# A change to a kernel

A Trainium2 kernel in raw Bass. Each change is traced through the code before it is run; then its result is given, and at the end why.

## The inputs

From the reference program:

~~~python
D_MODEL = 1024
BATCH = 1
SEQ = 512
DEPTH = 2
GRID_W = 64
ROPE_THETA = 10000.0
ATTN_HEADS = 8
ATTN_KV_HEADS = 2
ATTN_HEAD_DIM = 64
ATTN_WIDTH = ATTN_HEADS * ATTN_HEAD_DIM
KV_WIDTH = ATTN_KV_HEADS * ATTN_HEAD_DIM
Q_BLOCK = 128
CONV_CH = D_MODEL - ATTN_WIDTH
CONV_WIDTH = 31
CONV_PAD = CONV_WIDTH // 2
L0_IN = ATTN_WIDTH + 2 * KV_WIDTH + 2 * CONV_CH
RET_HEADS = 4
RET_KEY_DIM = D_MODEL // RET_HEADS
RET_VAL_DIM = 2 * RET_KEY_DIM
RET_QK_WIDTH = RET_HEADS * RET_KEY_DIM
RET_V_WIDTH = RET_HEADS * RET_VAL_DIM
L1_IN = 2 * RET_QK_WIDTH + 2 * RET_V_WIDTH
RET_CHUNK = 128
FFN_HIDDEN = -(-8 * D_MODEL // (3 * 256)) * 256
DEEPNORM_ALPHA = (2 * DEPTH) ** 0.25
DEEPNORM_BETA = (8 * DEPTH) ** -0.25
LN_EPS = 1e-5
RMS_EPS = 1e-6
kernel_name = 'hybrid_attn_conv_retention_encoder'
_drawn_inputs = setup_inputs
def setup_inputs(seed: int = 0) -> dict:
    key = jax.random.key(seed)
    ks = iter(jax.random.split(key, 40))
    def normal(shape, scale):
        return jax.random.normal(next(ks), shape, jnp.float32) * scale
    def gain(n):
        return 1.0 + normal((n,), 0.02)
    base_decay = jnp.asarray(np.log(1.0 - 2.0 ** (-5.0 - np.arange(RET_HEADS))), jnp.float32)
    d = D_MODEL
    inp = {}
    inp['x'] = normal((BATCH, SEQ, d), 1.0)
    inp['l0_w_in'] = normal((d, L0_IN), d ** -0.5)
    inp['l0_q_norm_g'] = gain(ATTN_HEAD_DIM)
    inp['l0_k_norm_g'] = gain(ATTN_HEAD_DIM)
    inp['l0_dw_w'] = normal((CONV_WIDTH, CONV_CH), CONV_WIDTH ** -0.5)
    inp['l0_dw_b'] = normal((CONV_CH,), 0.02)
    inp['l0_conv_norm_g'] = gain(CONV_CH)
    inp['l0_conv_norm_b'] = normal((CONV_CH,), 0.02)
    inp['l0_w_out'] = normal((ATTN_WIDTH + CONV_CH, d), (ATTN_WIDTH + CONV_CH) ** -0.5 * DEEPNORM_BETA)
    inp['l0_ln_mix_g'] = gain(d)
    inp['l0_ln_mix_b'] = normal((d,), 0.02)
    inp['l0_ffn_w_gate'] = normal((d, FFN_HIDDEN), d ** -0.5)
    inp['l0_ffn_w_up'] = normal((d, FFN_HIDDEN), d ** -0.5)
    inp['l0_ffn_w_down'] = normal((FFN_HIDDEN, d), FFN_HIDDEN ** -0.5 * DEEPNORM_BETA)
    inp['l0_ln_ffn_g'] = gain(d)
    inp['l0_ln_ffn_b'] = normal((d,), 0.02)
    inp['l1_w_in'] = normal((d, L1_IN), d ** -0.5)
    inp['l1_log_decay_fwd'] = base_decay * (1.0 + normal((RET_HEADS,), 0.05))
    inp['l1_log_decay_bwd'] = base_decay * (1.0 + normal((RET_HEADS,), 0.05))
    inp['l1_ret_norm_g'] = gain(RET_V_WIDTH)
    inp['l1_w_out'] = normal((RET_V_WIDTH, d), RET_V_WIDTH ** -0.5 * DEEPNORM_BETA)
    inp['l1_ln_mix_g'] = gain(d)
    inp['l1_ln_mix_b'] = normal((d,), 0.02)
    inp['l1_ffn_w_gate'] = normal((d, FFN_HIDDEN), d ** -0.5)
    inp['l1_ffn_w_up'] = normal((d, FFN_HIDDEN), d ** -0.5)
    inp['l1_ffn_w_down'] = normal((FFN_HIDDEN, d), FFN_HIDDEN ** -0.5 * DEEPNORM_BETA)
    inp['l1_ln_ffn_g'] = gain(d)
    inp['l1_ln_ffn_b'] = normal((d,), 0.02)
    return inp
def setup_inputs(seed=0):
    import zlib
    import numpy as np
    out = dict(_drawn_inputs(seed))
    spreads = {}
    factors = {'l0_q_norm_g': 8.0,
     'l0_k_norm_g': 8.0,
     'l0_dw_b': 8.0,
     'l0_conv_norm_g': 8.0,
     'l0_conv_norm_b': 8.0,
     'l1_ret_norm_g': 23.91,
     'l1_ln_mix_g': 2.69,
     'l1_ln_mix_b': 2.761,
     'l1_ln_ffn_g': 7.813,
     'l1_ln_ffn_b': 8.713}
    for name, (base, spread) in spreads.items():
        noise = np.random.default_rng([zlib.crc32(name.encode()), seed]).standard_normal(out[name].shape)
        drawn = base * np.exp(spread * noise) if base else spread * noise
        out[name] = __import__('jax').numpy.asarray(drawn.astype(out[name].dtype))
    for name, factor in factors.items():
        out[name] = (out[name] * factor).astype(out[name].dtype)
    return out
~~~

## The kernel

This version passes the check below. Parts that the changes do not touch are left out, as marked.

~~~python
from contextlib import ExitStack
import numpy as np
import concourse.bass as bass
from concourse import mybir
ALU = mybir.AluOpType
ACT = mybir.ActivationFunctionType
AX = mybir.AxisListType
F32 = mybir.dt.float32
F32R = mybir.dt.float32r
P = 128
SEQ = 512
D = 1024
TT = SEQ // P
KD = D // P
N = 512
HIDDEN = 2816
NH = HIDDEN // P
CHUNK = 2048
ALPHA = 4.0 ** 0.25
LN_EPS, RMS_EPS = 1e-5, 1e-6
# ... lines 21 to 23 left out
CT = 4
TAPS = 31
PAD = TAPS // 2
RH, RK, RV = 4, 256, 512
SPAN = 2 * SEQ - P
C_GLU = (0, 5)
# ... lines 30 to 32 left out
C_FFN0 = 11
C_DOWN0 = C_FFN0 + NH
C_RET = C_DOWN0 + NH // 2
C_OUT1 = C_RET + 6 * RH
C_FFN1 = C_OUT1 + 8
# ... lines 38 to 40 left out
SIDE_A, SIDE_B = (0, 1, 4, 5), (2, 3, 6, 7)
# ... lines 42 to 44 left out
BATCH = 4
# ... lines 46 to 53 left out
def build_encoder(nc, ins, out):
    ctx = ExitStack()
    with ctx:
        top = [-(-nc.sbuf_base // 32) * 32]
        def place(name, shape, dt, at=None):
            size = 4 * int(np.prod(shape[1:]))
            offset = top[0] if at is None else at
            if at is None:
                top[0] += -(-size // 32) * 32
            return nc.alloc_sbuf_tensor_at(name, shape, dt, offset=offset)
        x_tok = place("x_tok", [P, TT, D], F32)
        xt_at = top[0]
        xT_hi = place("xT_hi", [P, KD, SEQ], F32R)
        xT_lo = place("xT_lo", [P, KD, SEQ], F32R)
        raw = [place(f"raw{s}", [P, CHUNK], F32) for s in range(2)]
        w_hi = [place(f"w_hi{s}", [P, CHUNK], F32R) for s in range(2)]
# ... lines 70 to 75 stand in the diff
        qk_gain = place("qk_gain", [P, 2, HD], F32)
        rope0 = place("rope0", [P, TT, 2, HD // 2], F32)
        decay = place("decay", [P, 2, RH], F32)
        ret_gain = place("ret_gain", [P, RH * RV // P], F32)
# ... lines 80 to 85 stand in the diff
        q_ms = place("q_ms", [P, TT, HEADS], F32)
        q_scale = place("q_scale", [P, TT, HEADS], F32)
# ... lines 88 to 96 left out
        KB = 1024
# ... lines 98 to 115 left out
        z_hi = place("z_hi", [P, SEQ + 2 * PAD], F32R, xt_at + 24 * KB)
        z_lo = place("z_lo", [P, SEQ + 2 * PAD], F32R, xt_at + 28 * KB)
        zpad = place("zpad", [P, CT, SEQ + 2 * PAD], F32, work + 80 * KB)
# ... lines 119 to 140 left out
        ps = ctx.enter_context(nc.psum_tensor("ps", [P, 8, N], F32))
        def f32(ap):
            return ap.bitcast(F32)
        def sem(name):
            return ctx.enter_context(nc.semaphore(name))
# ... lines 146 to 150 left out
        out_landed = sem("out_landed")
        hi_made = sem("hi_made")
        lo_made = sem("lo_made")
        seam_lo_made = sem("seam_lo_made")
# ... lines 155 to 157 left out
        dve_own = sem("dve_own")
        stats_seen = sem("stats_seen")
# ... lines 160 to 165 stand in the diff
        resid_read = sem("resid_read")
        gate_read = sem("gate_read")
        up_read = sem("up_read")
# ... lines 169 to 171 left out
        z_made = sem("z_made")
# ... lines 173 to 179 left out
        z_hi_made = sem("z_hi_made")
        z_lo_made = sem("z_lo_made")
# ... lines 182 to 192 left out
        pool_own = sem("pool_own")
# ... lines 194 to 197 left out
        kT_lo_made = sem("kT_lo_made")
# ... lines 199 to 236 left out
        g_read = sem("g_read")
# ... lines 238 to 257 left out
        class Chunk:
            def __init__(self, first, turn=0, stride=2):
                self.s = first % 2
                self.first = first
                self.c = first + stride * turn
                self.nth = first // 2 + stride // 2 * turn
                self.lo = self.c + 1 - 2 * sum(first >= seam for seam in SEAMS)
        def wait_split(eng, c):
            for n, seam in enumerate(SEAMS):
                if seam <= c < seam + 2:
                    eng.wait_ge(seam_lo_made, 2 * n + c - seam + 1)
                    return
            eng.wait_ge(lo_made, Chunk(c).lo)
# ... lines 271 to 278 left out
        def make_hi(act, ch):
            act.wait_ge(raw_landed[ch.s], 16 * ch.nth + 16)
            if ch.first >= 2:
                act.wait_ge(chunk_used, ch.c - 1)
            act.activation(w_hi[ch.s][:], raw[ch.s][:], ACT.Copy).then_inc(hi_made, 1)
        def make_lo(eng, ch, made=lo_made):
            eng.wait_ge(hi_made, ch.c + 1)
            eng.tensor_tensor(w_lo[ch.s][:], raw[ch.s][:], f32(w_hi[ch.s][:]), ALU.subtract)\
               .then_inc(made, 1)
# ... lines 288 to 291 left out
        def _(sp):
# ... lines 293 to 295 left out
            for t in range(TT):
                sp.dma_start(x_tok[:, t, :], ins["x"][0, t * P:(t + 1) * P, :]).then_inc(x_landed[t], 16)
# ... lines 298 to 306 left out
            def norm_params(d, name):
                sp.dma_start(ln_gb[:, 0, :], ins[f"{name}_g"].partition_broadcast(P)).then_inc(gb_landed, 16)
                sp.dma_start(ln_gb[:, 1, :], ins[f"{name}_b"].partition_broadcast(P)).then_inc(gb_landed, 16)
            def ffn_loads(layer, c_ffn, c_down):
                for i in range(2):
                    for k, w in enumerate((gate_w[layer], up_w[layer])):
                        load(sp, Chunk(c_ffn + 2 * i + k), w[:, :, i * 256:i * 256 + 256])
                with sp.Fori(2, NH // 2) as i:
                    load(sp, Chunk(c_ffn, i), gate_w[layer][:, :, bass.ds(i * 256, 256)], looped=True)
# ... lines 316 to 322 stand in the diff
            norm_params(0, "l0_ln_mix")
# ... lines 324 to 330 stand in the diff
                    for c in range(2):
                        load(sp, Chunk(C_RET + c + 6 * h), W1[:, :, D * c + RK * h:D * c + RK * h + 256])
                for c in range(4):
                    col = 2 * D + RH * RV * (c // 2) + RV * h
                    load(sp, Chunk(C_RET + 2 + c + 6 * h), W1[:, 4 * (c % 2):4 * (c % 2) + 4, col:col + RV])
            for j in range(8):
                if j == 2:
                    sp.wait_ge(rot_made, 4 * RH)
                    norm_params(2, "l1_ln_mix")
                kt, col = 4 * (j % 4), N * (j // 4)
# ... lines 341 to 349 stand in the diff
            def mine(instruction):
                own[0] += 1
                instruction.then_inc(pool_own, 1)
                pool.wait_ge(pool_own, own[0])
            mine(nc.gpsimd.memset(ident[:], 0.0))
            mine(nc.gpsimd.affine_select(out=ident[:], in_=ident[:], compare_op=ALU.not_equal, fill=1.0,
                                         base=0, pattern=[[-1, P]], channel_multiplier=1))
            mine(nc.gpsimd.memset(minus_one[:], -1.0))
            nc.gpsimd.memset(minus_half[:], -0.5).then_inc(consts_made, 1)
            nc.gpsimd.memset(zpad[:], 0.0).then_inc(consts_made, 1)
# ... lines 360 to 362 left out
            for x in range(2):
                for out_half, (a, b) in enumerate(((0, 1), (1, 0))):
                    for in_half, table in enumerate((a, b)):
                        dims = slice(HD // 2 * in_half, HD // 2 * (in_half + 1))
# ... lines 367 to 375 stand in the diff
                    pool.wait_ge(part_tapped, n + 2)
                    if n:
                        pool.wait_ge(part_added, n)
                    nc.gpsimd.tensor_tensor(acc[:, 1, :], acc[:, 1, :], tap_part[:, n % 4, :], ALU.add)\
# ... lines 380 to 396 left out
            def diagonals(b):
                first, count = BATCH * b, min(BATCH, TAPS - BATCH * b)
# ... lines 399 to 424 left out
            def divide_outputs(n):
# ... lines 426 to 431 left out
                mine(nc.gpsimd.tensor_tensor(o, o_raw[n % 2][:, :, 0, :], o_raw[n % 2][:, :, 1, :], ALU.add))
                nc.gpsimd.tensor_tensor(o, o, row_inv[:, steps].unsqueeze(2).broadcast_to([P, GROUP, HD]), ALU.mult)\
                    .then_inc(o_divided, 1)
            for s in range(STEPS):
# ... lines 436 to 451 stand in the diff
            mine(nc.gpsimd.tensor_tensor(behind[:], ahead[:], mask[:], ALU.subtract))
            base = own[0]
            with pool.Fori(0, RH) as h:
# ... lines 455 to 459 left out
                pool.wait_ge(pool_own, base + 2 * h + 2)
                nc.gpsimd.tensor_tensor(mask[:], mask[:], mask_b[:], ALU.add).then_inc(exponent_made, 1)
                for t in range(TT):
# ... lines 463 to 471 stand in the diff
                             (qk_gain[:, 0, :], ins["l0_q_norm_g"].partition_broadcast(P)),
# ... lines 473 to 477 left out
            def xT_tile_hi(stage, t):
                for half in range(2):
                    n = 8 * stage + 2 * t + half
                    act.wait_ge(turned, n + 1)
                    nc.scalar.activation(xT_hi[:, 4 * half:4 * half + 4, t * P:(t + 1) * P],
                                         ps[:, t + 4 * half, :].rearrange("p (k c) -> p k c", c=P), ACT.Copy)\
                        .then_inc(xT_hi_made, 1)
# ... lines 485 to 490 left out
            def tap_products(count):
                ct = 1
                for k in range(tapped[0], min(tapped[0] + count, TAPS)):
                    tap = conv_par[:, ct, k:k + 1]
                    if k == 0:
                        act.wait_ge(par_landed, 16 * 6)
                        act.wait_ge(z_made, ct + 1)
                        nc.scalar.activation(acc[:, ct, :], zpad[:, ct, k:k + SEQ], ACT.Identity, scale=tap,
                                             bias=conv_par[:, ct, TAPS:TAPS + 1]).then_inc(part_tapped, 1)
# ... lines 500 to 517 left out
            def q_tile_hi(t):
                act.wait_ge(q_in_psum, t + 1)
                nc.scalar.activation(qT_hi[:, t, :, :], ps[:, SIDE_A[t], :].rearrange("p (j c) -> p j c", c=P), ACT.Copy)\
                    .then_inc(qT_hi_made, 1)
# ... lines 522 to 524 left out
            for t in range(TT):
                act.wait_ge(part_made, PM_KV + t + 1) if t < TT - 1 else act.wait_ge(chunk_used, C_KV + 1)
                nc.scalar.activation(k_sq[:, t, :], ps[:, SIDE_B[t], 0:KV * HD], ACT.Square).then_inc(k_sq_made, 1)
                nc.scalar.activation(v_parts[:, t, :, 0, :], ps[:, SIDE_B[t], KV * HD:2 * KV * HD].rearrange("p (g d) -> p g d", d=HD),
                                     ACT.Copy).then_inc(v_hi_made, 1)
# ... lines 530 to 532 left out
            for g in range(KV):
                act.wait_ge(k_in_psum, g + 1)
                for side in range(2):
                    rows = slice(HD * side, HD * side + HD)
                    nc.scalar.activation(kT_hi[rows, g, side, :], ps[rows, K_BANKS[g], :], ACT.Copy).then_inc(kT_hi_made, 1)
            tap_products(6)
            for t in range(TT):
                act.wait_ge(part_made, PM_Q + t + 1) if t < TT - 1 else act.wait_ge(chunk_used, C_Q + 2)
                nc.scalar.activation(q_sq[:, t, :], ps[:, SIDE_A[t], :], ACT.Square).then_inc(q_sq_made, 1)
                if t == 0:
                    make_hi(act, Chunk(C_GLU[1] + 1))
            tap_products(3)
            tap_products(5)
# ... lines 546 to 557 stand in the diff
                    act.wait_ge(max_made, s + 1)
                    if s >= 3:
# ... lines 560 to 565 stand in the diff
                    if u >= 3:
                        act.wait_ge(head_done, u - 2)
                    nc.scalar.activation(probT_hi[:, u % 3, :], ps[:, TURN_BANKS[u % 2], :], ACT.Copy)\
# ... lines 569 to 589 left out
                if s >= CONV_TO_FEATURES:
                    ct = s - CONV_TO_FEATURES
                    act.wait_ge(conv_back, ct + 1)
                    nc.scalar.activation(swished[:, ct, :], ps[:, BACK_BANKS[ct], :], ACT.Silu,
                                         bias=conv_par[:, ct, TAPS + 2:TAPS + 3],
                                         scale=conv_par[:, ct, TAPS + 1:TAPS + 2]).then_inc(silu_made, 1)
                    act.wait_ge(silu_made, ct + 1)
                    nc.scalar.activation(catT_hi[:, 4 + ct, :], swished[:, ct, :], ACT.Copy).then_inc(swish_hi_made, 1)
            def copy_outputs(n):
# ... lines 599 to 601 left out
                nc.scalar.activation(o_raw[n % 2][:], ps[:, OUT_BANKS[n % 2], :].rearrange("p (h c d) -> p h c d", c=2, d=HD),
                                     ACT.Copy).then_inc(o_copied, 1)
            def output_hi(t):
                act.wait_ge(o_turned, t + 1)
                nc.scalar.activation(catT_hi[:, 0:4, t * P:(t + 1) * P], ps[:, SPARE, :].rearrange("p (j c) -> p j c", c=P),
                                     ACT.Copy).then_inc(att_hi_made, 1)
            for s in range(LAST_STEP):
# ... lines 609 to 624 stand in the diff
                            act.wait_ge(part_made, pm + 2 * i + 1)
                        else:
                            make_hi(act, Chunk(c_ffn + 2, i))
                            act.wait_ge(chunk_used, c_ffn + 2 * i + 1)
                        act.wait_ge(up_read, f0 + 2 * i + m + 1)
                        nc.scalar.activation(tmp[m][:], ps[:, m, :], ACT.Silu).then_inc(gate_read, 1)
                    for m in range(2):
                        act.wait_ge(up_read, f0 + 2 * i + m + 3)
                        nc.scalar.activation(hT_hi[:, bass.ds(2 * i + m, 1), :], tmp[2 + m][:].unsqueeze(1), ACT.Copy)\
                            .then_inc(h_hi_made, 1)
                    make_hi(act, Chunk(c_ffn + 3, i))
                for j in range(NH // 2 - 2):
# ... lines 637 to 646 stand in the diff
                    for half in range(2):
                        act.wait_ge(rot_made, 4 * h + 2 * x + half + 1)
                        nc.scalar.activation(dst[:, half, :], tmp[2 + half][:], ACT.Copy).then_inc(rot_hi, 1)
# ... lines 650 to 654 left out
                for t in range(TT):
                    if t < TT - 1:
                        act.wait_ge(part_made, PM_RET + 8 * h + 2 + t + 1)
                    else:
                        act.wait_ge(chunk_used, C_RET + 6 * h + 4)
                    nc.scalar.activation(rv_hi[:, t, :], ps[:, SIDE_B[t], :], ACT.Copy).then_inc(rv_hi_made, 1)
                make_hi(act, Chunk(C_RET + 5, h, 6))
                for kt in range(TT):
# ... lines 663 to 665 left out
                    nc.scalar.activation(sT_hi[:, kt % 2, :], tmp[kt % 2][:], ACT.Copy).then_inc(sT_hi_made, 1)
                make_hi(act, Chunk(C_RET + 6, h, 6))
                for t in range(TT):
                    if t < TT - 1:
                        act.wait_ge(part_made, PM_RET + 8 * h + 5 + t + 1)
                    else:
                        act.wait_ge(chunk_used, C_RET + 6 * h + 6)
# ... lines 673 to 676 left out
                    nc.scalar.activation(tmp[2 + t % 2][:], ps[:, SIDE_A[t], :], ACT.Silu).then_inc(g_read, 1)
                make_hi(act, Chunk(C_RET + 7, h, 6))
            for q in range(32):
# ... lines 680 to 686 left out
                nc.scalar.activation(yT_hi[:, q % 8, :], ps[:, y_bank(q), :], ACT.Copy,
# ... lines 688 to 695 stand in the diff
                n, per_turn, turn = 0, 0, 0
                def value(self):
                    return self.n + self.per_turn * self.turn if self.per_turn else self.n
            own = Own()
            def mine(instruction, wait=True):
                instruction.then_inc(dve_own, 1)
                own.n += 1
                if wait:
                    dve.wait_ge(dve_own, own.value())
            def xT_tile_lo(stage, t):
                for half in range(2):
                    n = 8 * stage + 2 * t + half
                    dve.wait_ge(xT_hi_made, n + 1)
                    spot = (slice(None), slice(4 * half, 4 * half + 4), slice(t * P, (t + 1) * P))
                    nc.vector.tensor_tensor(xT_lo[spot], ps[:, t + 4 * half, :].rearrange("p (k c) -> p k c", c=P),
                                            f32(xT_hi[spot]), ALU.subtract).then_inc(xT_lo_made, 1)
            taps = [(ct, k) for ct in (0, 2) for k in range(TAPS)]
            tapped = [0]
            def conv(count):
                for ct, k in taps[tapped[0]:tapped[0] + count]:
                    if k == 0:
                        dve.wait_ge(par_landed, 16 * 6)
                        dve.wait_ge(z_made, ct + 1)
# ... lines 719 to 755 left out
            def q_tile_lo(t):
                dve.wait_ge(qT_hi_made, t + 1)
                nc.vector.tensor_tensor(qT_lo[:, t, :, :], ps[:, SIDE_A[t], :].rearrange("p (j c) -> p j c", c=P),
                                        f32(qT_hi[:, t, :, :]), ALU.subtract).then_inc(qT_lo_made, 1)
# ... lines 760 to 772 left out
            for g in range(KV):
                for side in range(2):
                    rows = slice(HD * side, HD * side + HD)
                    dve.wait_ge(kT_hi_made, 2 * g + side + 1)
                    nc.vector.tensor_tensor(kT_lo[rows, g, side, :], ps[rows, K_BANKS[g], :], f32(kT_hi[rows, g, side, :]),
                                            ALU.subtract).then_inc(kT_lo_made, 1)
            conv(7)
            for t in range(TT):
                dve.wait_ge(q_sq_made, t + 1)
                rope_tile(t, 0, SIDE_A[t], HEADS, q_roped[:, t, :], q_roped_made)
                mine(nc.vector.tensor_reduce(q_ms[:, t, :], q_sq[:, t, :].rearrange("p (h d) -> p h d", d=HD), AX.X, ALU.add))
                nc.vector.tensor_scalar(q_ms[:, t, :], q_ms[:, t, :], HD * RMS_EPS, None, ALU.add).then_inc(q_ms_made, 1)
# ... lines 785 to 797 stand in the diff
                    if h == 0:
                        dve.wait_ge(q_scale_made, t + 1)
                    dve.wait_ge(scores_made, s + 1)
# ... lines 801 to 806 stand in the diff
                    nc.vector.tensor_tensor(probT_lo[:, u % 3, :], ps[:, TURN_BANKS[u % 2], :], f32(probT_hi[:, u % 3, :]),
                                            ALU.subtract).then_inc(probT_lo_made, 1)
# ... lines 809 to 813 left out
                if s - 1 in CONV_TO_TOKENS:
                    t = CONV_TO_TOKENS.index(s - 1)
                    dve.wait_ge(conv_rstd, t + 1)
                    nc.vector.tensor_scalar(conv_norm[:, t, :], ps[:, CONV_BANK, :], moments[:, t, 0:1], rstd[:, t:t + 1],
                                            ALU.subtract, ALU.mult).then_inc(conv_normed, 1)
# ... lines 819 to 825 left out
            def variance(t, halves, made, eps):
                for i, x in enumerate(halves):
                    mine(nc.vector.bn_stats(stats[:, t, i, :], x), wait=(i == len(halves) - 1))
                if own.per_turn:
                    dve.sem_inc(stats_seen, 1)
                mine(nc.vector.bn_aggr(moments[:, t, :], stats[:, t, 0:len(halves), :]))
                nc.vector.tensor_scalar(var_eps[:, t:t + 1], moments[:, t, 1:2], eps, None, ALU.add).then_inc(made, 1)
            def output_lo(t):
                dve.wait_ge(att_hi_made, t + 1)
                nc.vector.tensor_tensor(catT_lo[:, 0:4, t * P:(t + 1) * P], ps[:, SPARE, :].rearrange("p (j c) -> p j c", c=P),
                                        f32(catT_hi[:, 0:4, t * P:(t + 1) * P]), ALU.subtract).then_inc(att_lo_made, 1)
            for s in range(LAST_STEP):
                attention_step(s)
# ... lines 839 to 874 stand in the diff
                        if m == 0:
# ... lines 876 to 878 left out
                        dve.wait_ge(gate_read, f0 + 2 * i + m + 3)
                        nc.vector.tensor_tensor(tmp[2 + m][:], tmp[m][:], ps[:, SIDE_A[2 + m], :], ALU.mult)\
                            .then_inc(up_read, 1)
                        dve.wait_ge(h_hi_made, h0 + 2 * i + m + 1)
                        nc.vector.tensor_tensor(hT_lo[:, bass.ds(2 * i + m, 1), :], tmp[2 + m][:].unsqueeze(1),
                                                f32(hT_hi[:, bass.ds(2 * i + m, 1), :]), ALU.subtract)\
                            .then_inc(h_lo_made, 1)
# ... lines 886 to 891 stand in the diff
            dve.sem_inc(ret_masked, FREE)
            dve.sem_inc(o_normed, FREE)
# ... lines 894 to 896 left out
            with dve.Fori(0, RH) as h:
                own.per_turn, own.turn = 16, h
                cos, sin = rope1[:, 0, :], rope1[:, 1, :]
                for x, hi, lo in ((0, rq_hi, rq_lo), (1, rk_hi, rk_lo)):
                    make_lo(dve, Chunk(C_RET + 2 + x, h, 6))
                    dve.wait_ge(chunk_used, C_RET + 6 * h + x + 1)
                    x1, x2 = ps[:, SIDE_A[2 * x], :], ps[:, SIDE_A[2 * x + 1], :]
                    for half, op in ((0, ALU.subtract), (1, ALU.add)):
                        mine(nc.vector.tensor_tensor(tmp[0][:], (cos, sin)[half], x1, ALU.mult), wait=False)
# ... lines 906 to 939 left out
                for t in range(TT):
                    dve.wait_ge(o_rstd, 4 * h + t + 1)
                    nc.vector.tensor_scalar(y_tok[:, t, bass.ds(h * RV, RV)], ps[:, SIDE_B[t], :], moments[:, t, 0:1],
                                            rstd[:, t:t + 1], ALU.subtract, ALU.mult).then_inc(o_normed, 1)
                make_lo(dve, Chunk(C_RET + 6, h, 6))
                for t in range(TT):
                    dve.wait_ge(g_read, 4 * h + t + 1 + FREE)
                    dve.wait_ge(o_normed, 4 * h + t + 1 + FREE)
                    y = y_tok[:, t, bass.ds(h * RV, RV)]
                    nc.vector.tensor_tensor(y, y, tmp[2 + t % 2][:], ALU.mult).then_inc(y_made, 1)
# ... lines 950 to 953 left out
            for q in range(32):
                kt, bank = q % 16, y_bank(q)
                dve.wait_ge(yT_hi_made, q + 1)
                nc.vector.scalar_tensor_tensor(yT_lo[:, q % 8, :], ps[:, bank, :], ret_gain[:, kt:kt + 1],
                                               f32(yT_hi[:, q % 8, :]), ALU.mult, ALU.subtract).then_inc(yT_lo_made, 1)
                if q % 4 == 3 and 7 <= q < 28:
                    make_lo(dve, Chunk(C_OUT1 + (q - 7) // 4 + 2))
# ... lines 961 to 969 stand in the diff
        @block.tensor
        def _(pe):
            def product(dst, a, b, start, stop):
                nc.tensor.matmul(dst, a[0], b[0], start=start, stop=False)
                nc.tensor.matmul(dst, a[0], b[1], start=False, stop=False)
# ... lines 975 to 982 stand in the diff
                    last.then_inc(turned, 1)
            def feature_tiles(ch, banks, bank_free, tokens=slice(0, SEQ), final=True):
                hi, lo = weights(ch, KD)
                for m in range(2):
                    bank_free(m)
                    cols = slice(m * P, (m + 1) * P)
                    for k in range(KD):
                        last = product(ps[:, banks[m], tokens], (hi[:, k, cols], lo[:, k, cols]),
# ... lines 991 to 997 stand in the diff
                        if half == 0:
                            split(j)
# ... lines 1000 to 1005 stand in the diff
                    hi, lo = weights(ch, rows)
# ... lines 1007 to 1020 left out
            def out_projection(c, n, sT, ready, stage, order, before_tiles):
                def part(ch, k, row, t):
                    hi, lo = weights(ch, 2)
# ... lines 1024 to 1045 left out
                for j, t in TAIL:
                    if t == 0:
                        wait_split(pe, c + n - 2 + j)
                        for k in range(2):
                            ready(2 * (n - 2 + j) + k)
                    for k in range(2):
                        last = part(Chunk(c + n - 2 + j), k, 2 * (n - 2 + j) + k, t)
                    if t == TT - 1:
# ... lines 1054 to 1065 stand in the diff
                turn(0, t)
            first_tiles(0, [Chunk(0), Chunk(1)], lambda j: wait_split(pe, j), lambda j, m: None)
            token_tiles([Chunk(C_KV)], SIDE_B, KD, 256, lambda t: None)
# ... lines 1069 to 1076 left out
            token_tiles([Chunk(C_Q), Chunk(C_Q + 1)], SIDE_A, 4, N, lambda t: pe.wait_ge(z_made, 2) if t == 0 else None,
                        k_transposes)
            def q_transposes(t):
                pe.wait_ge(q_roped_made, 2 * t + 2)
                for j in range(4):
                    last = nc.tensor.transpose(ps[:, SIDE_A[t], j * P:(j + 1) * P], q_roped[:, t, j * P:(j + 1) * P], ident[:])
                last.then_inc(q_in_psum, 1)
            wait_split(pe, C_GLU[1])
            feature_tiles(Chunk(C_GLU[1]), SIDE_B[0:2], lambda m: None)
# ... lines 1086 to 1094 stand in the diff
                    if s < 2:
                        pe.wait_ge(qT_lo_made, s + 1)
# ... lines 1097 to 1102 left out
                if 0 <= u < STEPS:
# ... lines 1104 to 1106 left out
                    if u == 1:
                        pe.wait_ge(z_made, 4)
# ... lines 1109 to 1178 left out
                           lambda row: pe.wait_ge(swish_lo_made, row - 3) if row >= 4 else None, 1,
                           ((0, 1), (2,), (3,)), before_tiles)
# ... lines 1181 to 1187 stand in the diff
                        pe.wait_ge(lo_made, ch.lo)
                        feature_tiles(ch, SIDE_A[2 * j:2 * j + 2], lambda m: pe.wait_ge(read, f0 + 2 * i + m + 1))
                out_projection(c_down, NH // 2, (hT_hi, hT_lo), lambda row: pe.wait_ge(h_lo_made, h0 + row + 1), stage,
# ... lines 1191 to 1202 stand in the diff
                for kt in range(TT):
                    for half in range(2):
# ... lines 1205 to 1208 left out
                for kt in range(TT):
                    pe.wait_ge(sT_lo_made, 4 * h + kt + 1)
                    for t in range(TT):
                        tok = slice(t * P, (t + 1) * P)
                        last = product(ps[:, SIDE_B[t], :], (sT_hi[:, kt % 2, tok], sT_lo[:, kt % 2, tok]),
                                       (rv_hi[:, kt, :], rv_lo[:, kt, :]), kt == 0, kt == TT - 1)
                        if kt == TT - 1:
                            last.then_inc(o_made, 1)
# ... lines 1217 to 1222 stand in the diff
                elif q == 2:
                    pe.wait_ge(g_read, 4 * RH + FREE)
                if q < RH * TT and q % TT == 0:
                    pe.wait_ge(y_made, 4 * (q // TT + 1))
                if q == 20:
                    pe.wait_ge(resid_read, TT)
# ... lines 1229 to 1234 left out
            def y_part(q, t):
                ch, k, tok = Chunk(C_OUT1 + q // 4), q % 4, slice(t * P, (t + 1) * P)
                hi, lo = weights(ch, 4)
# ... lines 1238 to 1256 left out
            for j, t in TAIL:
                if t == 0:
                    wait_split(pe, C_FFN1 - 2 + j)
                    pe.wait_ge(yT_lo_made, 28 + 4 * j)
                for q in range(24 + 4 * j, 28 + 4 * j):
                    last = y_part(q, t)
                if t == TT - 1:
# ... lines 1264 to 1271 stand in the diff
    row, col = (t // GRID_W).astype(np.float32), (t % GRID_W).astype(np.float32)
    def angles(head_dim):
# ... lines 1274 to 1306 left out
~~~

## The check

Each version is built for the chip and then run in the instruction-level simulator with its race detector on. The run must end, and the outputs must be finite and agree with the reference within bounds. A version can fail by a data race, a semaphore race, a deadlock, NaN or inf, wrong values, a read of memory that it has not written, or a refusal by the build. The simulator fills memory that was never written with NaN and refuses most reads of bytes that still belong to an earlier tile.

## Change 1, to the kernel above

~~~diff
--- before.py
+++ after.py
@@ -70,6 +70,7 @@
         w_lo = [place(f"w_lo{s}", [P, CHUNK], F32R) for s in range(2)]
         gb_at = top[0]
         ln_gb = place("ln_gb", [P, 2, D], F32)
+        tmp_at = top[0]
         tmp = [place(f"tmp{i}", [P, N], F32) for i in range(4)]
         ident = place("ident", [P, P], F32)
         conv_par = place("conv_par", [P, CT, TAPS + 3], F32)
@@ -80,6 +81,10 @@
         minus_half = place("minus_half", [P, 16], F32)
         minus_one = place("minus_one", [P, GROUP], F32)
         stats = place("stats", [P, TT, 2, 6], F32)
+        squares = place("squares", [P, D], F32, tmp_at)
+        x_sum = place("x_sum", [P, TT, 2], F32)
+        x_mean = place("x_mean", [P, TT], F32)
+        minus_mean = place("minus_mean", [P, TT], F32)
         moments = place("moments", [P, TT, 2], F32)
         var_eps = place("var_eps", [P, TT], F32)
         rstd = place("rstd", [P, TT], F32)
@@ -160,6 +165,7 @@
         turned = sem("turned")
         xT_hi_made = sem("xT_hi_made")
         xT_lo_made = sem("xT_lo_made")
+        mean_made = sem("mean_made")
         var_made = sem("var_made")
         rstd_made = sem("rstd_made")
         x_normed = sem("x_normed")
@@ -316,7 +322,7 @@
                     load(sp, Chunk(c_ffn + 1, i), up_w[layer][:, :, bass.ds(i * 256, 256)], looped=True)
                 for j in range(NH // 2):
                     if j == 2:
-                        sp.wait_ge(x_normed, 4 * (2 * layer + 1))
+                        sp.wait_ge(x_normed, 8 * (2 * layer + 1))
                         norm_params(2 * layer + 1, f"l{layer}_ln_ffn")
                     load(sp, Chunk(c_down + j), down_w[layer][:, 2 * j:2 * j + 2, :])
             sp.wait_ge(conv_turned, TT)
@@ -324,7 +330,7 @@
             ffn_loads(0, C_FFN0, C_DOWN0)
             for c in range(2):
                 load(sp, Chunk(C_RET + c), W1[:, :, D * c:D * c + 256])
-            sp.wait_ge(x_normed, 4 * 2)
+            sp.wait_ge(x_normed, 8 * 2)
             sp.dma_start(rope1[:], ins["rope1"]).then_inc(rope1_landed, 16)
             for h in range(RH):
                 if h:
@@ -341,9 +347,11 @@
                 load(sp, Chunk(C_OUT1 + j), WO1[:, kt:kt + 4, col:col + N])
             ffn_loads(1, C_FFN1, C_DOWN1)
             for t in range(TT):
-                sp.wait_ge(x_normed, 4 * 3 + t + 1)
-                sp.dma_start(out[0, t * P:(t + 1) * P, :], x_tok[:, t, :]).then_inc(out_landed, 16)
-            sp.wait_ge(out_landed, 16 * TT)
+                for half in range(2):
+                    sp.wait_ge(x_normed, 8 * 3 + 2 * t + half + 1)
+                    sp.dma_start(out[0, t * P:(t + 1) * P, N * half:N * half + N], x_tok[:, t, N * half:N * half + N])\
+                        .then_inc(out_landed, 16)
+            sp.wait_ge(out_landed, 16 * 2 * TT)
         @block.gpsimd
         def _(pool):
             own = [0]
@@ -367,9 +375,6 @@
                         nc.gpsimd.tensor_tensor(rope_gain[:, :, x, out_half, dims], rope0[:, :, table, :],
                                                 qk_gain[:, x, dims].unsqueeze(1).broadcast_to([P, TT, HD // 2]), ALU.mult)\
                             .then_inc(rope_gain_made, 1)
-            def lo_at_seam(c):
-                for k in range(2):
-                    make_lo(pool, Chunk(c + k), seam_lo_made)
             added = [0]
             def add_taps(count):
                 for n in range(added[0], min(added[0] + count, TAPS - 1)):
@@ -436,16 +441,21 @@
                 attention_step(s)
             for n in (STEPS // GROUP - 2, STEPS // GROUP - 1):
                 divide_outputs(n)
-            def norm_rstd(d):
-                for t in range(TT):
-                    pool.wait_ge(var_made, 4 * d + t + 1)
-                    nc.gpsimd.tensor_tensor(rstd[:, t:t + 1], var_eps[:, t:t + 1], minus_half[:, 0:1], ALU.pow)\
-                        .then_inc(rstd_made, 1)
-            norm_rstd(0)
-            lo_at_seam(C_FFN0)
-            norm_rstd(1)
-            lo_at_seam(C_RET)
-            pool.wait_ge(x_normed, 4 * 2)
+            def norm_rstd(d, t):
+                pool.wait_ge(var_made, 4 * d + t + 1)
+                mine(nc.gpsimd.tensor_scalar(var_eps[:, t:t + 1], var_eps[:, t:t + 1], LN_EPS, None, ALU.add))
+                nc.gpsimd.tensor_tensor(rstd[:, t:t + 1], var_eps[:, t:t + 1], minus_half[:, 0:1], ALU.pow)\
+                    .then_inc(rstd_made, 1)
+            def seam(d, c):
+                norm_rstd(d, 0)
+                norm_rstd(d, 1)
+                make_lo(pool, Chunk(c), seam_lo_made)
+                norm_rstd(d, 2)
+                make_lo(pool, Chunk(c + 1), seam_lo_made)
+                norm_rstd(d, 3)
+            seam(0, C_FFN0)
+            seam(1, C_RET)
+            pool.wait_ge(x_normed, 8 * 2)
             mine(nc.gpsimd.iota(mask[:], pattern=[[1, SPAN]], base=-(SEQ - P), channel_multiplier=-1,
                                 allow_small_or_imprecise_dtypes=True))
             mine(nc.gpsimd.tensor_scalar(ahead[:], mask[:], 0.0, None, ALU.max))
@@ -463,9 +473,9 @@
                     pool.wait_ge(o_var, 4 * h + t + 1)
                     nc.gpsimd.tensor_tensor(rstd[:, t:t + 1], var_eps[:, t:t + 1], minus_half[:, 0:1], ALU.pow)\
                         .then_inc(o_rstd, 1)
-            norm_rstd(2)
-            lo_at_seam(C_FFN1)
-            norm_rstd(3)
+            seam(2, C_FFN1)
+            for t in range(TT):
+                norm_rstd(3, t)
         @block.scalar
         def _(act):
             for dst, src in ((conv_par[:], ins["conv_par"]),
@@ -546,12 +556,13 @@
             for t in range(2):
                 q_tile_hi(t)
             tap_products(TAPS)
+            for t in range(2, TT):
+                q_tile_hi(t)
             glu_sigmoids(1)
             act.preload_act_table(ACT.Exp)
-            for t in range(2, TT):
-                q_tile_hi(t)
-            act.wait_ge(z_made, 4)
-            nc.scalar.activation(z_hi[:], zpad[:, 3, :], ACT.Copy).then_inc(z_hi_made, 1)
+            def z_tile_hi():
+                act.wait_ge(z_made, 4)
+                nc.scalar.activation(z_hi[:], zpad[:, 3, :], ACT.Copy).then_inc(z_hi_made, 1)
             def attention_step(s):
                 if s < STEPS:
                     t, h = s // HEADS, s % HEADS
@@ -560,6 +571,8 @@
                         act.wait_ge(prob_turned, s - 2)
                     nc.scalar.activation(tmp[s % 3][:], ps[:, SCORE_BANKS[s % 2], :], ACT.Exp, bias=neg_max[:, s:s + 1],
                                          scale=q_scale[:, t, h:h + 1], accum_out=row_sum[:, s:s + 1]).then_inc(exp_made, 1)
+                if s == 0:
+                    z_tile_hi()
                 u = s - 2
                 if 0 <= u < STEPS:
                     act.wait_ge(prob_turned, u + 1)
@@ -609,16 +622,24 @@
                 attention_step(s)
             copy_outputs(STEPS // GROUP - 1)
             output_hi(TT - 1)
-            def seam(stage, c):
-                for t in range(TT):
-                    xT_tile_hi(stage, t)
-                    if t == 1:
-                        make_hi(act, Chunk(c))
-                    if t == 2:
-                        make_hi(act, Chunk(c + 1))
+            def variance(d, t):
+                act.wait_ge(mean_made, 4 * d + t + 1)
+                nc.scalar.activation(squares[:], x_tok[:, t, :], ACT.Square, bias=minus_mean[:, t:t + 1], scale=D ** -0.5,
+                                     accum_out=var_eps[:, t:t + 1]).then_inc(var_made, 1)
+                act.wait_ge(var_made, 4 * d + t + 1)
+            def seam(d, c):
+                variance(d, 0)
+                variance(d, 1)
+                make_hi(act, Chunk(c))
+                xT_tile_hi(d + 1, 0)
+                variance(d, 2)
+                xT_tile_hi(d + 1, 1)
+                make_hi(act, Chunk(c + 1))
+                variance(d, 3)
+                xT_tile_hi(d + 1, 2)
+                xT_tile_hi(d + 1, 3)
             def swiglu(layer, c_ffn, c_down, pm):
                 g0, f0 = NH * layer, (NH + 2) * layer
-                act.sem_inc(gate_read, 2)
                 with act.Fori(0, NH // 2) as i:
                     for m in range(2):
                         if m == 0:
@@ -637,10 +658,11 @@
                     make_hi(act, Chunk(c_down + j + 2))
             for j in range(2):
                 make_hi(act, Chunk(C_OUT0 + 2 + j))
-            seam(1, C_FFN0)
+            act.sem_inc(gate_read, 2)
+            seam(0, C_FFN0)
             swiglu(0, C_FFN0, C_DOWN0, PM_FFN0)
-            seam(2, C_RET)
             act.sem_inc(g_read, FREE)
+            seam(1, C_RET)
             with act.Fori(0, RH) as h:
                 make_hi(act, Chunk(C_RET + 2, h, 6))
                 for x, dst in ((0, rq_hi), (1, rk_hi)):
@@ -688,8 +710,11 @@
                                      scale=ret_gain[:, kt:kt + 1]).then_inc(yT_hi_made, 1)
                 if q % 4 == 3 and 7 <= q < 28:
                     make_hi(act, Chunk(C_OUT1 + (q - 7) // 4 + 2))
-            seam(3, C_FFN1)
+            act.sem_inc(gate_read, 2)
+            seam(2, C_FFN1)
             swiglu(1, C_FFN1, C_DOWN1, PM_FFN1)
+            for t in range(TT):
+                variance(3, t)
         @block.vector
         def _(dve):
             class Own:
@@ -785,13 +810,9 @@
                 if t == 0:
                     make_lo(dve, Chunk(C_GLU[1] + 1))
             conv(4)
-            for t in range(2):
+            for t in range(TT):
                 q_tile_lo(t)
             glu_products(1)
-            for t in range(2, TT):
-                q_tile_lo(t)
-            dve.wait_ge(z_hi_made, 1)
-            nc.vector.tensor_tensor(z_lo[:], zpad[:, 3, :], f32(z_hi[:]), ALU.subtract).then_inc(z_lo_made, 1)
             def attention_step(s):
                 if s < STEPS:
                     t, h = s // HEADS, s % HEADS
@@ -801,6 +822,9 @@
                     mine(nc.vector.tensor_reduce(row_max[:, s:s + 1], ps[:, SCORE_BANKS[s % 2], :], AX.X, ALU.max))
                     nc.vector.tensor_scalar(neg_max[:, s:s + 1], row_max[:, s:s + 1], q_scale[:, t, h:h + 1], -1.0,
                                             ALU.mult, ALU.mult).then_inc(max_made, 1)
+                if s == 1:
+                    dve.wait_ge(z_hi_made, 1)
+                    nc.vector.tensor_tensor(z_lo[:], zpad[:, 3, :], f32(z_hi[:]), ALU.subtract).then_inc(z_lo_made, 1)
                 u = s - 3
                 if 0 <= u < STEPS:
                     dve.wait_ge(probT_hi_made, u + 1)
@@ -839,36 +863,44 @@
             output_lo(TT - 1)
             for j in range(2):
                 make_lo(dve, Chunk(C_OUT0 + 2 + j))
+            def add_residual(t, half, made=None):
+                cols = slice(N * half, N * half + N)
+                added = nc.vector.scalar_tensor_tensor(x_tok[:, t, cols], x_tok[:, t, cols], ALPHA, ps[:, t + 4 * half, :],
+                                                       ALU.mult, ALU.add, accum_out=x_sum[:, t, half:half + 1])
+                if made is not None:
+                    added.then_inc(made, 1)
+                else:
+                    mine(added, wait=(half == 1))
             def layer_norm(d, tile_sums, halves=(0, 1), turn=True):
-                def first(t):
+                for t in range(TT):
                     tile_sums(t)
                     for half in halves:
-                        cols = slice(N * half, N * half + N)
-                        mine(nc.vector.scalar_tensor_tensor(x_tok[:, t, cols], x_tok[:, t, cols], ALPHA,
-                                                            ps[:, t + 4 * half, :], ALU.mult, ALU.add), wait=(half == 1))
-                    variance(t, [x_tok[:, t, 0:N], x_tok[:, t, N:D]], var_made, LN_EPS)
-                def second(t):
+                        add_residual(t, half)
+                    sums = x_sum[:, t, 0:1], x_sum[:, t, 1:2]
+                    nc.vector.tensor_scalar(minus_mean[:, t:t + 1], *sums, -D ** -1.5, ALU.add, ALU.mult).then_inc(mean_made, 1)
+                    mine(nc.vector.tensor_scalar(x_mean[:, t:t + 1], *sums, 1 / D, ALU.add, ALU.mult))
                     if t == 0:
                         dve.wait_ge(gb_landed, 32 * (d + 1))
+                    for half in range(2):
+                        cols = slice(N * half, N * half + N)
+                        mine(nc.vector.scalar_tensor_tensor(ps[:, t + 4 * half, :], x_tok[:, t, cols], x_mean[:, t:t + 1],
+                                                            ln_gb[:, 0, cols], ALU.subtract, ALU.mult), wait=(half == 1))
+                    if turn and t >= 2:
+                        xT_tile_lo(d + 1, t - 2)
                     dve.wait_ge(rstd_made, 4 * d + t + 1)
-                    mine(nc.vector.scalar_tensor_tensor(x_tok[:, t, :], x_tok[:, t, :], moments[:, t, 0:1], ln_gb[:, 0, :],
-                                                        ALU.subtract, ALU.mult))
-                    nc.vector.scalar_tensor_tensor(x_tok[:, t, :], x_tok[:, t, :], rstd[:, t:t + 1], ln_gb[:, 1, :],
-                                                   ALU.mult, ALU.add).then_inc(x_normed, 1)
-                for t in range(TT):
-                    first(t)
-                    second(t)
-                    if turn and t:
-                        xT_tile_lo(d + 1, t - 1)
+                    for half in range(2):
+                        cols = slice(N * half, N * half + N)
+                        nc.vector.scalar_tensor_tensor(x_tok[:, t, cols], ps[:, t + 4 * half, :], rstd[:, t:t + 1],
+                                                       ln_gb[:, 1, cols], ALU.mult, ALU.add).then_inc(x_normed, 1)
                 if turn:
-                    xT_tile_lo(d + 1, TT - 1)
+                    for t in range(TT - 2, TT):
+                        xT_tile_lo(d + 1, t)
             def sums(pm, c_last):
                 def wait(t):
                     dve.wait_ge(part_made, pm + t + 1) if t < TT - 1 else dve.wait_ge(chunk_used, c_last + 1)
                 return wait
             def swiglu(layer, c_ffn, c_down, pm):
                 h0, f0 = NH * layer, (NH + 2) * layer
-                dve.sem_inc(up_read, 2)
                 with dve.Fori(0, NH // 2) as i:
                     make_lo(dve, Chunk(c_ffn + 2, i))
                     for m in range(2):
@@ -886,6 +918,7 @@
                     make_lo(dve, Chunk(c_ffn + 3, i))
                 for j in range(NH // 2 - 2):
                     make_lo(dve, Chunk(c_down + j + 2))
+            dve.sem_inc(up_read, 2)
             layer_norm(0, sums(PM_OUT0, C_FFN0 - 1))
             swiglu(0, C_FFN0, C_DOWN0, PM_FFN0)
             layer_norm(1, sums(PM_DOWN0, C_RET - 1))
@@ -961,9 +994,9 @@
                 if q == 19:
                     for t in range(TT):
                         sums(PM_OUT1A, C_OUT1 + 3)(t)
-                        nc.vector.scalar_tensor_tensor(x_tok[:, t, 0:N], x_tok[:, t, 0:N], ALPHA, ps[:, t, :],
-                                                       ALU.mult, ALU.add).then_inc(resid_read, 1)
+                        add_residual(t, 0, resid_read)
             dve.wait_ge(resid_read, TT)
+            dve.sem_inc(up_read, 2)
             layer_norm(2, sums(PM_OUT1B, C_FFN1 - 1), halves=(1,))
             swiglu(1, C_FFN1, C_DOWN1, PM_FFN1)
             layer_norm(3, sums(PM_DOWN1, N_CHUNKS - 1), turn=False)
@@ -975,8 +1008,9 @@
                 return nc.tensor.matmul(dst, a[1], b[0], start=False, stop=stop)
             def weights(ch, k):
                 return tuple(w[ch.s][:].rearrange("p (k n) -> p k n", k=k) for w in (w_hi, w_lo))
-            def turn(stage, t):
+            def turn(stage, t, ready=lambda half: None):
                 for half in range(2):
+                    ready(half)
                     for k in range(4):
                         last = nc.tensor.transpose(ps[:, t + 4 * half, k * P:(k + 1) * P],
                                                    x_tok[:, t, (4 * half + k) * P:(4 * half + k + 1) * P], ident[:])
@@ -991,7 +1025,7 @@
                                        (xT_hi[:, k, tokens], xT_lo[:, k, tokens]), k == 0, k == KD - 1)
                     if final:
                         last.then_inc(chunk_used if m else part_made, 1)
-            def first_tiles(stage, chunks, split, bank_free):
+            def first_tiles(stage, chunks, split, bank_free, turns=lambda t: None):
                 for half in range(2):
                     pe.wait_ge(xT_lo_made, 8 * stage + 4 * half + 4)
                     for j, ch in enumerate(chunks):
@@ -1000,6 +1034,8 @@
                         feature_tiles(ch, SIDE_A[2 * j:2 * j + 2],
                                       (lambda m, j=j: bank_free(j, m)) if half == 0 else (lambda m: None),
                                       slice(half * SEQ // 2, (half + 1) * SEQ // 2), half == 1)
+                        if half == 0:
+                            turns(2 + j)
             def token_tiles(chunks, banks, rows, cols, bank_free, after_first=lambda: None):
                 for j, ch in enumerate(chunks):
                     pe.wait_ge(lo_made, ch.lo)
@@ -1054,12 +1090,14 @@
                         last.then_inc(chunk_used, 1)
                     elif j:
                         last.then_inc(part_made, 1)
-                if stage is not None:
-                    for t in range(TT):
-                        turn_when_normed(stage, t)
+                    early_turns(stage, j, t)
+            def early_turns(stage, j, t):
+                if stage is not None and (j, t) == (0, 3):
+                    turn_when_normed(stage, 0)
+                elif stage is not None and (j, t) == (1, 3):
+                    turn_when_normed(stage, 1)
             def turn_when_normed(stage, t):
-                pe.wait_ge(x_normed, 4 * (stage - 1) + t + 1)
-                turn(stage, t)
+                turn(stage, t, lambda half: pe.wait_ge(x_normed, 8 * (stage - 1) + 2 * t + half + 1))
             pe.wait_ge(pool_own, 2)
             for t in range(TT):
                 pe.wait_ge(x_landed[t], 16)
@@ -1086,9 +1124,8 @@
             for t in range(2):
                 q_transposes(t)
             wait_split(pe, C_GLU[1] + 1)
-            feature_tiles(Chunk(C_GLU[1] + 1), SIDE_B[2:4], lambda m: pe.wait_ge(kT_lo_made, 4) if m == 0 else None)
-            for t in range(2, TT):
-                q_transposes(t)
+            feature_tiles(Chunk(C_GLU[1] + 1), SIDE_B[2:4],
+                          lambda m: [q_transposes(t) for t in range(2, TT)] if m else pe.wait_ge(kT_lo_made, 4))
             def attention_step(s):
                 if s < STEPS:
                     t, h = s // HEADS, s % HEADS
@@ -1181,7 +1218,8 @@
             def swiglu(layer, c_ffn, c_down, stage):
                 h0, f0 = NH * layer, (NH + 2) * layer
                 first_tiles(2 * layer + 1, [Chunk(c_ffn), Chunk(c_ffn + 1)], lambda j: wait_split(pe, c_ffn + j),
-                            lambda j, m: pe.wait_ge((gate_read, up_read)[j], f0 + m + 1))
+                            lambda j, m: pe.wait_ge((gate_read, up_read)[j], f0 + m + 1),
+                            lambda t: turn_when_normed(2 * layer + 1, t))
                 with pe.Fori(1, NH // 2) as i:
                     for j, read in enumerate((gate_read, up_read)):
                         ch = Chunk(c_ffn + j, i)
@@ -1191,12 +1229,10 @@
                                ((2, 3), (0, 1)),
                                lambda tiles: pe.wait_ge(up_read, f0 + NH + 2) if tiles == (0, 1) else None)
             swiglu(0, C_FFN0, C_DOWN0, 2)
-            for j in range(2):
-                wait_split(pe, C_RET + j)
-            with pe.Fori(0, RH) as h:
-                chunks = [Chunk(C_RET + j, h, 6) for j in range(2)]
-                first_tiles(2, chunks, lambda j: pe.wait_ge(lo_made, chunks[j].lo),
-                            lambda j, m: pe.wait_ge(g_read, 4 * h + 2 * j + m + 1))
+            def queries_and_keys(h, split, turns=lambda t: None):
+                first_tiles(2, [Chunk(C_RET + j, h, 6) for j in range(2)], split,
+                            lambda j, m: pe.wait_ge(g_read, 4 * h + 2 * j + m + 1), turns)
+            def rest_of_head(h):
                 token_tiles([Chunk(C_RET + 2, h, 6), Chunk(C_RET + 3, h, 6)], SIDE_B, 4, N,
                             lambda t: pe.wait_ge(o_normed, 4 * h + t + 1))
                 pe.wait_ge(rot_lo, 4 * h + 4)
@@ -1217,6 +1253,11 @@
                     if kt < TT - 1:
                         last.then_inc(sT_used, 1)
                 token_tiles([Chunk(C_RET + 4, h, 6), Chunk(C_RET + 5, h, 6)], SIDE_A, 4, N, lambda t: None)
+            queries_and_keys(0, lambda j: wait_split(pe, C_RET + j), lambda t: turn_when_normed(2, t))
+            with pe.Fori(0, RH - 1) as h:
+                rest_of_head(h)
+                queries_and_keys(h + 1, lambda j: pe.wait_ge(lo_made, Chunk(C_RET + j, h + 1, 6).lo))
+            rest_of_head(RH - 1)
             def turn_y(q):
                 if q == 0:
                     pe.wait_ge(o_normed, 4 * RH + FREE)
@@ -1264,8 +1305,7 @@
                     last.then_inc(chunk_used, 1)
                 elif j:
                     last.then_inc(part_made, 1)
-            for t in range(TT):
-                turn_when_normed(3, t)
+                early_turns(3, j, t)
             swiglu(1, C_FFN1, C_DOWN1, None)
 def rope_tables():
     t = np.arange(SEQ)
~~~

### Trace

1. Hunk list.
- Hunks 1, 2: `tmp_at`; `squares` [P, 1024] F32 over `tmp[0]`, `tmp[1]`; small new `x_sum`, `x_mean`, `minus_mean`.
- Hunk 3: semaphore `mean_made`.
- Hunks 4, 5, 6 (SP): `x_normed` thresholds become 8 per stage; the output DMA goes by halves, `out_landed` to 16*2*TT.
- Hunks 7 to 9 (Pool): `lo_at_seam` removed; `norm_rstd(d, t)` adds LN_EPS through `mine`, then takes the power; `seam` interleaves it with `make_lo`; called for stages 0, 1, 2, and 3 by tile.
- Hunks 10, 11 (ACT): q tiles 2 and 3 before `glu_sigmoids(1)`; `z_hi` moves into attention step 0.
- Hunks 12 to 14 (ACT): `variance` by Square with `accum_out`; new `seam`; `gate_read` and `g_read` credits move ahead of the seams.
- Hunks 15 to 19 (DVE): q tiles together; `z_lo` in step 1; new `layer_norm` through `x_sum` and PSUM banks t, t+4; `up_read` credit moved; residual sums.
- Hunks 20 to 27 (PE): `turn` gets `ready`; `first_tiles` gets `turns`; `early_turns`; q transposes inside `feature_tiles`; retention loop rotated.

2. Does `squares` (4096 bytes, exactly `tmp[0]` plus `tmp[1]` at 2048 each) collide? The ACT write follows `act.wait_ge(mean_made, 4 * d + t + 1)`, and DVE increments `mean_made` after all its earlier uses of `tmp` in queue order. The next DVE write of `tmp[0]`, in retention, follows `dve.wait_ge(rstd_made, 4 * d + t + 1)`, which Pool raises only after `var_made`. Next ACT writes come after `act.wait_ge(var_made, ...)`. These close the aliasing.

3. Is the variance right? `minus_mean = (s0 + s1) * -D**-1.5` is minus mean over sqrt(D). Square of `x * D**-0.5 + minus_mean`, summed over 1024 columns, is the population variance. `scalar_tensor_tensor` puts half sums in `x_sum`; stage 2 takes half 0 from `add_residual(t, 0, resid_read)`, closed by `dve.wait_ge(resid_read, TT)`, and half 1 from `mine(added, wait=True)`. Both sums exist before use.

4. Are the PSUM writes of the norm legal and free? The DVE operands are `x_tok` and `ln_gb` in SBUF, starting at partition 0, and the F32 output is banks t and t+4. The Trainium skill, on PSUM, lets VectorE write 4-byte dtypes there. The bank is final for tile t by `part_made` or `chunk_used`. `turn` rewrites bank t+4*half only after `x_normed >= 8 * (stage - 1) + 2 * t + half + 1`, which the reading instruction raises. While PE writes bank 0, DVE may read bank 4, a different bank. No collision.

5. Can the seam deadlock? TAIL is left out. `early_turns` needs tile 0's (1,0) entry before (0,3); the definition is unseen, so this is not decided here, though a named list of pairs suggests an interleaved order. With (1,0) earlier: PE increments `chunk_used` at (0,3) and then waits for `x_normed` 1. DVE tile 0 needs `rstd_made` 1, Pool needs `var_made` 1, ACT `variance(0)` needs `mean_made` 1; all available. ACT then runs `variance(1)`, which needs (1,1). `make_hi(Chunk(11))` needs `chunk_used >= 10`, met at (0,3). DVE tile 2 waits for `xT_tile_hi(1, 0)`, which ACT issues before `variance(2)`. Tile 3 needs `chunk_used` 11 at (1,3), raised before turn 1. PE then needs `xT_lo_made` 8*1+4 = 12, tiles 0 and 1, made at DVE trips 2 and 3. Turns 2 and 3 come after chunks j=0 and j=1. No cycle appears in the printed lines.

6. Do the early credits free banks too soon? `first_tiles` writes banks 0, 1 and then 4, 5, the banks of tiles 0 and 1. `pe.wait_ge(xT_lo_made, 8 * stage + 4 * half + 4)` already covers their last reader. Turns 2 and 3 use banks 2, 6, 3, 7. In layer 1, `gate_read` is 2 + 22 = 24 before the credit, and f0 = 24, so waits for 25 and 26 are met by the credit; DVE had already waited for 24. `up_read` has the same totals. Sound.

7. Retention rotation: head 0 runs outside, the loop h = 0..2 runs the rest of h and then queries and keys of h+1, and the rest of head 3 follows. `g_read` for head 3 needs 4*3+1 to 16, met by FREE credits plus three heads' Silu reads if FREE is 4. FREE is unseen, but the formula is unchanged.

8. z and q moves: ACT makes `z_hi` after exp 0, and DVE takes `z_hi_made` at step 1. Exp 0 needs only `max_made` 1 from DVE step 0. q transposes 2 and 3 need `q_roped_made` 6 and 8, raised before DVE reaches the products of GLU. Fine.

9. Pool counting. `mine` does `own[0] += 1`, increments `pool_own`, and waits for `own[0]`. New `norm_rstd` relies on it: `mine(... var_eps + LN_EPS)`, then `tensor_tensor(rstd, var_eps, minus_half, ALU.pow)`. Does the wait match the real count at every call?
 Stages 0 and 1 come before the retention loop, and every inc shown there goes through `mine`, so the wait is exact.
 Then `base = own[0]`, and `with pool.Fori(0, RH) as h:` holds `pool.wait_ge(pool_own, base + 2 * h + 2)`. Each trip therefore raises `pool_own` by 2: trip 0 reaches base+2, trip 2 base+6, trip 3 base+8. The raising lines (455 to 459) are left out, but the wait formula demands them.

10. After the loop the printed text runs directly from `.then_inc(o_rstd, 1)` to `seam(2, C_FFN1)`; no line adds 8 to `own[0]`. Static `mine` calls in the body could add at most their traced number once, 2 rather than 8. An explicit correction inside lines 455 to 459 cannot be excluded, but the old code called no `mine` after the loop and needed none.
 So with `own[0] = base`, `seam(2)`, tile 0: the add raises `pool_own` from base+8 to base+9 on completion, while the wait asks for base+1. It passes at once. Tile 1 asks for base+2, and the last add (stage 3, tile 3) is the eighth: it asks for base+8, still already met. None of the eight waits covers its own add.

11. Does something else order the add and the power? Between them stands only that wait. Both touch `var_eps[:, t:t + 1]`: the add writes it and the power reads it. The add carries no other semaphore. The Trainium skill says consecutive Pool instructions are no barrier between cores and that completion gates only what waits on the semaphore. For equal partitions each core takes its share in turn, so silicon might well give right values. But the check's detector asks for ordering, and this kernel waits even for same-partition Pool chains, as `mine(... o_raw add)` before the multiply on `o` shows. The read is unordered on every schedule, so a data race on `var_eps` in stage 2.

12. Weighing: the stale count at `seam(2, C_FFN1)` is met on every schedule if the unseen loop lines leave `own[0]` alone or add only traced calls. The TAIL order is a lesser doubt, for deadlock at the first seam. Wrong values are less likely, since the operands agree. The forecast is that the detector reports a race between the Pool add and the Pool power on `var_eps`.

Verdict before the run: it fails with a data race (chance of passing: 20 in 100).

### Result

The version failed with a data race.

~~~text
RaceCondition: Single-core race (core 0)
READ(var_eps_77) without proper synchronization with prior op WRITE(var_eps_77) which is Pool instruction #164, but this READ is only synchronized with Pool instructions through #163.
Prior Instruction I-683 :  PL TensorScalarPtr wait:S[var_made]>=9 out=[dt.float32@var_eps_77_set:[[4, 128], [1, 1]]] in=[dt.float32@var_eps_77_set:[[4, 128], [1, 1]], 0.00001] op0=AluOpType.add reverse0=False op1=AluOpType.bypass reverse1=False apply_transpose=False is_tensor_scalar_addr=False is_scalar_tensor_tensor=False is_tensor_tensor_scan=False negate_second_output=False  update:S[pool_own]++1
Current Instruction I-685 :  PL TensorTensor wait:S[pool_own]>=35 out=[dt.float32@rstd_78_set:[[4, 128], [1, 1]]] in=[dt.float32@var_eps_77_set:[[4, 128], [1, 1]], dt.float32@minus_half_69_set:[[16, 128], [1, 1]]] op=AluOpType.pow  update:S[rstd_made]++1
~~~

## Trying a fix

Steps 9 and 10 found it. `var_made` >= 9 is 4 * 2 + 0 + 1, stage 2, tile 0, and `pool_own` >= 35 is the stale wait before the `ALU.pow` that reads `var_eps`; Pool #164 is the uncovered LN_EPS add. A repair must make `own[0]` absolute, base + 2 * RH, after the loop.

~~~diff
--- before.py
+++ after.py
@@ -474,4 +474,5 @@
                     nc.gpsimd.tensor_tensor(rstd[:, t:t + 1], var_eps[:, t:t + 1], minus_half[:, 0:1], ALU.pow)\
                         .then_inc(o_rstd, 1)
+            own[0] = base + 2 * RH
             seam(2, C_FFN1)
             for t in range(TT):
~~~

The loop's own wait, `base + 2 * h + 2`, implies two increments per trip, so the first add afterwards asks for base + 9, its own completion, and all eight later adds are covered. An assignment rather than an addition also holds if left-out lines moved `own[0]` during tracing. Were the trips to raise fewer than two, Pool would deadlock, which the old wait excludes. Stages 2 and 3 may still hide another ordering fault; none appears in the printed lines. Chance of passing: 84 in 100.

The patched version passed the check.

The lines that raise `pool_own` in the loop, among 455 to 459, are left out, and the loop's own wait shows only that there are at least two increments a trip. The run confirms the count: fewer than two increments a trip would have left Pool waiting forever, and more would have left the wait stale. The word "must" in the try is too strong: a semaphore of its own for the later adds, counted from zero, would order each add before its power as well. The assignment cures the fault and gives up nothing of the change, since it adds no instruction and only raises the values that existing waits ask for. No other printed place shows the slip. No hunk was tested alone, and the patched version was not run on a chip.

## Why change 1 failed

The deciding rule comes from the code and the message: a wait orders a read after a write only if it cannot pass before the write has completed. Here the only wait between the two is on the semaphore that the add raises, so its target has to include the add's increment. A count kept while the program is built grows once per traced `mine` call, while a run-time loop raises the semaphore on every trip. Before the change no `mine` followed that loop, so the stale count was harmless there.

Both operands start at partition 0 and span 128 partitions, so one core handles both accesses to each value. The Trainium skill's GPSIMD engine page gives the stale read for different cores. Harm on a chip is unclear and not run.

The trace in hindsight. Steps 9 to 11 decided it, and they hold. Step 1 miscounts: the diff has 28 hunks, and those of PE are 20 to 28, not 20 to 27; nothing later rests on it.

Step 10 rested partly on left-out lines 455 to 459. Its base + 1 holds only if nothing there is counted; two traced calls would make it base + 3, and both are below the loop's base + 8. The failing run shows that those lines did not bring the count up to date.

Step 5's doubt over the unseen `TAIL` is settled for the check, since the patched version keeps those lines and ends. The same run clears the aliasing and bank questions of steps 2 and 4 for the simulator only.

To carry over. When a change adds calls to a counted-wait helper after a run-time loop that also raises its semaphore, bring the build-time counter up to date before the first new call, so that it includes trips times increments per trip, or give the new calls a semaphore and a count of their own.
